# A change to a kernel

A Trainium2 kernel in raw Bass. Each change is traced through the code before it is run; then its result is given, and at the end why.

## The inputs

From the reference program:

~~~python
D_MODEL = 1024
BATCH = 1
SEQ = 256
DEPTH = 2
HEAD_DIM = 64
N_HEADS_A = 4
DIFF_DIM = HEAD_DIM // 2
N_HEADS_B = 4
N_HEADS_C = 4
N_HEADS_D = 4
BRANCH_WIDTH = 4 * HEAD_DIM
N_BRANCHES = 4
ROPE_THETA = 500000.0
ROPE_FRACTION = 4
Q_BLOCK = 128
DILATED_PATTERNS = ((128, 1), (512, 4), (2048, 16))
D_FF = 2048
CONV_WIDTH = 3
LN_EPS = 1e-5
DEEPNORM_ALPHA = (2.0 * DEPTH) ** 0.25
DEEPNORM_BETA = (8.0 * DEPTH) ** -0.25
kernel_name = 'hybrid_gated_parallel_mixers_deepnorm'
_drawn_inputs = setup_inputs
def setup_inputs(seed: int = 0) -> dict:
    key = jax.random.key(seed)
    ks = jax.random.split(key, 24)
    f32 = jnp.float32
    n = lambda k, shape: jax.random.normal(k, shape, dtype=f32)
    in_cols = 12 * BRANCH_WIDTH + N_HEADS_D + N_BRANCHES * D_MODEL
    x = n(ks[0], (BATCH, SEQ, D_MODEL))
    c = n(ks[1], (BATCH, D_MODEL))
    positions = (jnp.arange(SEQ, dtype=jnp.int32)[None, :]
                 + jax.random.randint(ks[2], (BATCH, 1), 0, 1024, dtype=jnp.int32))
    return {
        'x': x,
        'c': c,
        'positions': positions,
        'w_ada': n(ks[3], (DEPTH, D_MODEL, 6 * D_MODEL)) * D_MODEL ** -0.5,
        'b_ada': 0.02 * n(ks[4], (DEPTH, 6 * D_MODEL)),
        'w_in': n(ks[5], (DEPTH, D_MODEL, in_cols)) * D_MODEL ** -0.5,
        'lam_q1': 0.1 * n(ks[6], (DEPTH, DIFF_DIM)),
        'lam_k1': 0.1 * n(ks[7], (DEPTH, DIFF_DIM)),
        'lam_q2': 0.1 * n(ks[8], (DEPTH, DIFF_DIM)),
        'lam_k2': 0.1 * n(ks[9], (DEPTH, DIFF_DIM)),
        'subln_g': 1.0 + 0.02 * n(ks[10], (DEPTH, HEAD_DIM)),
        'forget_b': 4.0 + 0.5 * n(ks[11], (DEPTH, N_HEADS_D)),
        'w_branch': n(ks[12], (DEPTH, N_BRANCHES, BRANCH_WIDTH, D_MODEL)) * BRANCH_WIDTH ** -0.5,
        'w_o': n(ks[13], (DEPTH, D_MODEL, D_MODEL)) * D_MODEL ** -0.5 * DEEPNORM_BETA,
        'ln1_g': 1.0 + 0.02 * n(ks[14], (DEPTH, D_MODEL)),
        'ln1_b': 0.02 * n(ks[15], (DEPTH, D_MODEL)),
        'w_up': n(ks[16], (DEPTH, D_MODEL, 2 * D_FF)) * D_MODEL ** -0.5,
        'conv_w': n(ks[17], (DEPTH, CONV_WIDTH, 2 * D_FF)) * CONV_WIDTH ** -0.5,
        'conv_b': 0.02 * n(ks[18], (DEPTH, 2 * D_FF)),
        'w_down': n(ks[19], (DEPTH, D_FF, D_MODEL)) * D_FF ** -0.5 * DEEPNORM_BETA,
        'ln2_g': 1.0 + 0.02 * n(ks[20], (DEPTH, D_MODEL)),
        'ln2_b': 0.02 * n(ks[21], (DEPTH, D_MODEL)),
    }
def setup_inputs(seed=0):
    import zlib
    import numpy as np
    out = dict(_drawn_inputs(seed))
    spreads = {}
    factors = {'b_ada': 2.748,
     'lam_q1': 8.0,
     'lam_k1': 8.0,
     'lam_q2': 5.157,
     'lam_k2': 8.0,
     'subln_g': 22.23,
     'forget_b': 26.592,
     'conv_b': 7.64}
    for name, (base, spread) in spreads.items():
        noise = np.random.default_rng([zlib.crc32(name.encode()), seed]).standard_normal(out[name].shape)
        drawn = base * np.exp(spread * noise) if base else spread * noise
        out[name] = __import__('jax').numpy.asarray(drawn.astype(out[name].dtype))
    for name, factor in factors.items():
        out[name] = (out[name] * factor).astype(out[name].dtype)
    return out
~~~

## The kernel

This version passes the check below. Parts that the changes do not touch are left out, as marked.

~~~python
import math
from contextlib import ExitStack
import numpy as np
import concourse.bass as bass
from concourse import mybir
ALU = mybir.AluOpType
ACT = mybir.ActivationFunctionType
AX_X = mybir.AxisListType.X
F32 = mybir.dt.float32
F32R = mybir.dt.float32r
I32 = mybir.dt.int32
P = 128
D = 1024
SEQ = 256
DEPTH = 2
RB = SEQ // P
KT = D // P
DFF = 2048
FT = 2 * DFF // P
HD = 64
BW = 4 * HD
NBR = 4
EPS = 1e-5
# ... lines 24 to 26 left out
CA, CC = 4, 8
# ... lines 28 to 30 left out
UNITS = 60
U_IN, U_GATE, U_BR, U_O, U_UP, U_DOWN = 0, 12, 28, 32, 36, 52
IN_BLOCKS = [(2 * BW, "RT"), (4 * BW, "TR"), (8 * BW, "RT"), (10 * BW, "TR"), (0, "RR"), (6 * BW, "RR")]
O_ORDER = [(0, 0), (1, 0), (0, 1), (1, 1)]
# ... lines 35 to 41 stand in the diff
for _w in range(UNITS):
    STREAM.append(("w", _w))
    if _w - 2 in ADA_STEPS:
        STREAM.append(("ada", ADA_STEPS.index(_w - 2)))
NSTREAM = len(STREAM)
AT = {u: n for n, u in enumerate(STREAM)}
PRE_ADA = 8
assert NSTREAM % RAW == 0 and PRE_ADA % RAW == 0 and UNITS % SPLIT == 0
MM_GROUPS = [(u, 0) for u in range(1, 28, 2)] + [(28 + q, t) for q in range(4) for t in range(2)] \
    + [(34, 0), (35, 0)] + [(u, 0) for u in range(37, 52, 2)] + [(58, 0), (59, 0)]
NMM = len(MM_GROUPS)
# ... lines 53 to 59 stand in the diff
def small_bank_uses():
    uses = [("x", 0, j) for j in range(4)]
    for u in range(UNITS):
        i = score_head(u)
# ... lines 64 to 74 left out
SMALL = small_bank_uses()
NSMALL = len(SMALL)
S_AT = {k: n for n, k in enumerate(SMALL)}
PRE_SMALL = 6
assert NSMALL % 2 == 0
SCORES = [k for k in SMALL if k[0] == "s"]
K_AT = {k[1:]: n for n, k in enumerate(SCORES)}
NSC = len(SCORES)
PROBS = 5
def prob_slot(i, j):
# ... lines 85 to 90 stand in the diff
C_DIL = C_CAUSAL + 3 * P
C_NU = C_DIL + 3 * P
C_FREQ = C_NU + 2 * SEQ
C_LI = C_FREQ + CA + CC
NCONST = C_LI + 2 * DEPTH
# ... lines 96 to 125 left out
ONE = 1
class Own:
    def __init__(self, eng, sem, per_layer):
        self.eng, self.sem, self.per_layer = eng, sem, per_layer
        self.before, self.n, self.layer = 0, 0, 0
    def mark(self, ins):
        ins.then_inc(self.sem, 1)
        self.n += 1
        return self.n
    def after(self, n):
        self.eng.wait_ge(self.sem, self.layer * self.per_layer + (self.before + n))
    def link(self, ins):
        self.after(self.mark(ins))
    def enter(self, layer):
# ... lines 140 to 146 stand in the diff
        def sb(name, shape, dt=F32):
            return ctx.enter_context(nc.sbuf_tensor(name, shape, dt))
        def sem(name):
            return ctx.enter_context(nc.semaphore(name))
# ... lines 151 to 153 left out
        xr = sb("xr", [P, RB, D])
        h_hi = sb("h_hi", [P, KT, SEQ], F32R)
        h_lo = sb("h_lo", [P, KT, SEQ], F32R)
# ... lines 157 to 160 left out
        with ExitStack() as phase:
            def early(name, shape):
                return phase.enter_context(nc.sbuf_tensor(name, shape, F32))
# ... lines 164 to 170 left out
        act_lo = sb("act_lo", [P, 16, SEQ], F32R)
        v_a = sb("v_a", [P, RB, BW])
        v_c = sb("v_c", [P, RB, BW])
        v_of = {"A": v_a, "B": v_b, "C": v_c, "D": v_d}
        with ExitStack() as phase:
            h_f32 = phase.enter_context(nc.sbuf_tensor("h_f32", [P, KT, SEQ], F32))
# ... lines 177 to 182 stand in the diff
            y_a = phase.enter_context(nc.sbuf_tensor("y_a", [P, 4, SEQ], F32))
            y_g = phase.enter_context(nc.sbuf_tensor("y_g", [P, 4, SEQ], F32))
            th = phase.enter_context(nc.sbuf_tensor("th", [P, 4, SEQ], F32))
        with ExitStack() as phase:
            gated = phase.enter_context(nc.sbuf_tensor("gated", [P, 2, 4, SEQ], F32))
# ... lines 188 to 195 left out
        g_row = sb("g_row", [P, D])
        ln_g = sb("ln_g", [P, D])
        ln_b = sb("ln_b", [P, D])
        tab = sb("tab", [P, NCONST])
# ... lines 200 to 207 stand in the diff
        wf_hi = sb("wf_hi", [P, KT, 4], F32R)
        wf_lo = sb("wf_lo", [P, KT, 4], F32R)
        f_b = sb("f_b", [P, DEPTH, 4])
# ... lines 211 to 231 left out
        stats = sb("stats", [P, RB, 2, 6])
        mv = sb("mv", [P, RB, 2])
        ve = sb("ve", [P, 8])
        rstd = sb("rstd", [P, 8])
        nhalf = sb("nhalf", [P, 8])
        def psum(name):
            return ctx.enter_context(nc.psum_tensor(name, [P, 512], F32))
        mm = [ctx.enter_context(nc.psum_tensor(f"mm{i}", [P, 4, SEQ], F32)) for i in range(2)]
        small = [psum("small0"), psum("small1")]
        turn = psum("turn")
        ov = psum("ov")
        idn = tab[:, C_IDN:C_IDN + P]
# ... lines 244 to 246 left out
        mm_full = sem("mm_full")
        mm_free = [sem("mm_free0"), sem("mm_free1")]
        s_full = sem("s_full")
        s_free = [sem("s_free0"), sem("s_free1")]
        tr_full, tr_free = sem("tr_full"), sem("tr_free")
        ov_full, ov_free = sem("ov_full"), sem("ov_free")
        small_in, x_in = sem("small_in"), sem("x_in")
        cv_in, g_in, ln_in = sem("cv_in"), sem("g_in"), sem("ln_in")
        h_hi_ready, h_lo_ready = sem("h_hi_ready"), sem("h_lo_ready")
        rope_ready = sem("rope_ready")
        f_ready, lf_ready, wf_ready = sem("f_ready"), sem("lf_ready"), sem("wf_ready")
        z_ready, log_ready, la_ready = sem("z_ready"), sem("log_ready"), sem("la_ready")
        sm_ready, exp_ready = sem("sm_ready"), sem("exp_ready")
        mix_ready = sem("mix_ready")
        pt_ready, pv_done = sem("pt_ready"), sem("pv_done")
        o_ready = sem("o_ready")
        br_hi_ready, br_lo_ready = sem("br_hi_ready"), sem("br_lo_ready")
        gate_ready, merged_ready = sem("gate_ready"), sem("merged_ready")
        m_hi_ready, m_lo_ready = sem("m_hi_ready"), sem("m_lo_ready")
        half_ready, acc_ready, mod_ready = sem("half_ready"), sem("acc_ready"), sem("mod_ready")
        cv_ready, base_ready, conv_ready = sem("cv_ready"), sem("base_ready"), sem("conv_ready")
        tanh_ready, prod_ready = sem("tanh_ready"), sem("prod_ready")
# ... lines 269 to 277 stand in the diff
        ada_v, in_v, o_v, up_v, down_v = (ktiles(w) for w in (w_ada, w_in, w_o, w_up, w_down))
        br_v = w_branch.rearrange("l n (k p) d -> p (l n k) d", p=P)
        def wide(slot):
            return raw[:, slot, :].rearrange("p (k n) -> p k n", k=4)
        block = ctx.enter_context(nc.Block())
        @block.sync
        def _(sp):
            def slot_free(n, layer):
                if n < RAW:
                    sp.wait_ge(acc_ready, 2 + n // 2 + 1) if n % 2 else sp.wait_ge(half_ready, 2 + n // 2 + 1)
                    sp.wait_ge(lo_ready, layer * UNITS + ONE)
                    return
                kind, w = STREAM[n - RAW]
                if kind == "w":
                    sp.wait_ge(lo_ready, layer * UNITS + (ONE + w + 1))
                else:
                    sp.wait_ge(acc_ready if w % 2 else half_ready, layer * 12 + (4 + w // 2 + 1))
# ... lines 295 to 300 stand in the diff
                sp.dma_start(wide(a % RAW), ada_v[:, 4 * (a % 2):4 * (a % 2) + 4,
                                                  512 * (a // 2):512 * (a // 2) + 512]).then_inc(raw_in[a % RAW], 16)
            with sp.Fori(0, DEPTH) as l:
                k_d = [sp.snap(l * KT + 4 * i) for i in range(2)]
                k_f = [sp.snap(l * 2 * KT + 4 * i) for i in range(4)]
                for n, (kind, w) in enumerate(STREAM):
                    slot = n % RAW
                    dst = wide(slot)
                    if kind == "ada":
                        chunk, half = w // 4, w % 4
# ... lines 311 to 323 left out
                    elif w < U_UP:
                        ob, kb = O_ORDER[w - U_O]
                        src = o_v[:, bass.ds(k_d[kb], 4), 512 * ob:512 * ob + 512]
                    elif w < U_DOWN:
                        m = (w - U_UP) // 2
                        col = DFF * (m % 2) + 512 * (m // 2)
                        src = up_v[:, bass.ds(k_d[w % 2], 4), col:col + 512]
                    else:
                        ob, kb = DOWN_ORDER[w - U_DOWN]
                        src = down_v[:, bass.ds(k_f[kb], 4), 512 * ob:512 * ob + 512]
# ... lines 334 to 342 stand in the diff
            pool.dma_start(xr[:, :, :], x.rearrange("b (r p) d -> p (b r) d", p=P)).then_inc(x_in, 16)
            pool.dma_start(pos_i[:, :], positions.rearrange("b (r p) -> p (b r)", p=P),
                           allow_slow_non_contiguous=True).then_inc(x_in, 16)
            for i, v in enumerate((lam_q1, lam_k1, lam_q2, lam_k2)):
                pool.dma_start(lam_in[:, i, :, :], v.partition_broadcast(P)).then_inc(x_in, 16)
# ... lines 348 to 375 stand in the diff
            act.sem_inc(pt_ready, ONE)
            act.wait_ge(s_full, 1)
# ... lines 378 to 384 stand in the diff
            act.activation(sin_t[:, :, :], ang[:, :, :], ACT.Sin).then_inc(pre_act, 1)
            act.activation(cos_t[:, :, :], ang_c[:, :, :], ACT.Sin).then_inc(pre_act, 1)
            with act.Fori(0, DEPTH) as l:
                own.enter(l)
                def hi(w):
# ... lines 390 to 393 left out
                    act.wait_ge(mm_full if kind else unit_done, l * (NMM if kind else NPLAIN) + (ONE + n_done))
                    act.activation(w_hi[:, w % SPLIT, :], raw[:, s, :], ACT.Copy).then_inc(hi_ready, 1)
                def modulate(which):
                    act.wait_ge(mod_ready, l * 8 + (4 if which == 0 else 12))
                    for j in range(4):
                        k = S_AT[("x", which, j)]
# ... lines 400 to 415 stand in the diff
                    return mm[n % 2], mm_free[n % 2]
                def projections(b):
                    bank, free = mm_wait(2 * b + 1)
                    if b == 5:
                        act.wait_ge(s_full, l * NSMALL + (PRE_SMALL + S_AT[("qk", "A", 1)] + 1))
                    where = [(v_a, q_T[0]), (k_T[0], v_b), (v_c, q_T[1]), (k_T[1], v_d)]
                    for half in range(2):
                        src = bank[:, 2 * half:2 * half + 2, :]
                        if b < 4:
                            dst = where[b][half]
                            scale = 0.125 if dst in (q_T[0], q_T[1]) else 1.0
# ... lines 427 to 429 left out
                        own.mark(ins) if half == 0 else ins.then_inc(free, 1)
                def gate(g):
                    bank, free = mm_wait(U_GATE + 2 * g + 1)
                    act.activation(gates[:, g // 2, 4 * (g % 2):4 * (g % 2) + 4, :], bank[:, :, :], ACT.Tanh,
                                   scale=0.5).then_inc(free, 1)
# ... lines 435 to 464 left out
                def qk_T(b):
                    s = 0 if b == "A" else 1
                    for j in range(2):
# ... lines 468 to 470 left out
                        act.activation(dst[:, :, :], small[k % 2][:, :].rearrange("p (t q) -> p t q", t=2), ACT.Copy,
                                       scale=0.125 if (b, j) == ("C", 0) else 1.0).then_inc(s_free[k % 2], 1)
# ... lines 473 to 481 left out
                def conv_base(m):
                    bank, _ = mm_wait(U_UP + 2 * m + 1)
# ... lines 484 to 486 left out
                    for t in range(4):
                        f = 16 * (m % 2) + 4 * (m // 2) + t
                        act.activation(y[:, t, :], bank[:, t, :], ACT.Identity, bias=cv[:, 96 + f:97 + f],
                                       scale=cv[:, 64 + f:65 + f]).then_inc(base_ready, 1)
# ... lines 491 to 536 left out
        def _(dve):
# ... lines 538 to 540 left out
            def ada_unit(slot, half, buf):
                for k in range(4):
# ... lines 543 to 546 left out
                    else:
                        ins = dve.scalar_tensor_tensor(out=acc[:, buf, :], in0=wk, scalar=sc, in1=acc[:, buf, :],
# ... lines 549 to 551 left out
                    else:
                        ins.then_inc(acc_ready if half else half_ready, 1)
# ... lines 554 to 560 left out
            dve.wait_ge(s_free[0], 2)
            own.link(dve.tensor_scalar(sc_tmp[:, 1, :], sc_tmp[:, 1, :], 0.5, 0.5, ALU.mult, ALU.add))
            own.link(dve.tensor_tensor(sc_col[:, :], sc_tmp[:, 0, :], sc_tmp[:, 1, :], ALU.mult))
            for a in range(PRE_ADA):
                dve.wait_ge(raw_in[a % RAW], 16 * (a // RAW + 1))
                if a % 2 == 0 and a >= 4:
                    dve.wait_ge(s_full, 2 + a // 2 - 1)
                if a % 2:
# ... lines 569 to 575 stand in the diff
                ins = dve.tensor_reduce(lam_s[:, i, :], lam_in[:, 2 * i, :, :], AX_X, ALU.add)
                own.link(ins)
            dve.sem_inc(pre_dve, 1)
            own.link(dve.tensor_copy(pos_f[:, :], pos_i[:, :]))
            for r in range(RB):
                ins = dve.tensor_scalar(ang[:, r, :], tab[:, C_FREQ:C_FREQ + CA + CC], pos_f[:, r:r + 1], None, ALU.mult)
# ... lines 582 to 586 left out
            for bits in (5, 13, 21, 60):
                part = rest if bits == 60 else math.floor(rest * 2.0 ** bits) / 2.0 ** bits
# ... lines 589 to 600 left out
            for l0 in range(DEPTH):
                own.link(dve.tensor_scalar(sub_g[:, l0, :], sub_g[:, l0, :], tab[:, C_LI + DEPTH + l0:C_LI + DEPTH + l0 + 1],
                                           None, ALU.mult))
            dve.wait_ge(s_free[1], 2)
            for k in range(4):
                dve.wait_ge(s_full, 2 + k + 1)
                column(k, k // 2, k % 2, b_col[:, 4 * k:4 * k + 4]).then_inc(s_free[k % 2], 1)
# ... lines 608 to 614 stand in the diff
                def lo(w):
                    n = AT[("w", w)]
                    dve.wait_ge(hi_ready, l * UNITS + (w + 1))
                    dve.tensor_tensor(w_lo[:, w % SPLIT, :], raw[:, n % RAW, :], w_hi[:, w % SPLIT, :].bitcast(F32),
                                      ALU.subtract).then_inc(lo_ready, 1)
                def ada(a):
# ... lines 621 to 623 left out
                    if a % 2 == 0 and blk >= 2:
                        dve.wait_ge(s_full, l * NSMALL + (PRE_SMALL + S_AT[("ada", blk - 2, 0)] + 1))
# ... lines 626 to 628 left out
                def s_wait(key):
                    k = S_AT[key]
                    dve.wait_ge(s_full, l * NSMALL + (PRE_SMALL + k + 1))
                    return small[k % 2], s_free[k % 2]
                def ada_out(blk):
                    bank, free = s_wait(("ada", blk, 0))
                    chunk, half = blk // 2, blk % 2
                    if chunk in GATE_CHUNKS:
# ... lines 637 to 639 left out
                        dve.tensor_tensor(g, bank[:, :], g, ALU.add).then_inc(free, 1)
                        return
                    if chunk < NEXT_CHUNKS:
                        dst_row = chunk
                        b0 = (DEPTH - 1) * 48 + 8 * chunk + 4 * half
                        bias = b_col[:, b0:b0 + 4]
                    else:
# ... lines 647 to 663 stand in the diff
                                      fb_cur[:, :].unsqueeze(1).broadcast_to([P, RB, 4]), ALU.add).then_inc(f_ready, 1)
                    dve.wait_ge(f_ready, l + 1)
                    dve.sem_inc(tr_free, 1)
                def log_forget():
# ... lines 668 to 670 left out
                    dve.tensor_copy(lf_b[:, :, :], f_lf[:, :, :].rearrange("p r h -> p (r h)").unsqueeze(2)
                                    .broadcast_to([P, 8, P])).then_inc(lf_ready, 1)
# ... lines 673 to 675 left out
                def head_first(i):
                    b, h = HEADS[i]
                    for j in range(2 if b == "A" else 1):
                        k = K_AT[(i, j)]
                        bank, free = s_wait(("s", i, j))
# ... lines 681 to 688 left out
                        scale = 32.0 ** -0.5 if b == "A" else 1.0
# ... lines 690 to 731 left out
                def rope(b):
                    n, r0, half = (16, 0, CA) if b == "A" else (8, CA, CC)
# ... lines 734 to 744 left out
                    dve.tensor_tensor(x2, t[2], t[3], ALU.add).then_inc(rope_ready, 1)
                def branch_rows(o):
                    b = ORDER[o]
                    dve.wait_ge(ov_full, l * 4 + (o + 1))
                    if o >= 1:
                        dve.wait_ge(s_full, l * NSMALL + (PRE_SMALL + S_AT[("o", o - 1, 0)] + 1))
                    src = ov[:, :].rearrange("p (r h d) -> p r h d", r=RB, h=4)
                    if b in "CD":
                        ins = dve.tensor_tensor(o_rows[:, :, :, :], src,
# ... lines 754 to 757 left out
                    dve.sem_inc(ov_free, 1)
                    if b == "A":
                        own.link(dve.tensor_tensor(o_sq[:, :, :, :], o_rows[:, :, :, :], o_rows[:, :, :, :], ALU.mult))
                        own.link(dve.tensor_reduce(ve[:, 0:8].rearrange("p (r h) -> p r h", r=RB), o_sq[:, :, :, :],
# ... lines 762 to 768 stand in the diff
                            ALU.mult))
                        own.link(dve.tensor_tensor(
                            o_rows[:, :, :, :].rearrange("p r h d -> p (r h) d"),
                            o_rows[:, :, :, :].rearrange("p r h d -> p (r h) d"),
                            sub_cur[:, :].unsqueeze(1).broadcast_to([P, 8, HD]), ALU.mult))
                    dve.sem_inc(o_ready, 1)
                def branch_lo(o):
                    bank, free = s_wait(("o", o, 0))
                    n = "ABCD".index(ORDER[o])
                    dve.wait_ge(br_hi_ready, l * 4 + (o + 1))
                    dve.tensor_tensor(br_lo[:, 2 * n:2 * n + 2, :], bank[:, :].rearrange("p (t q) -> p t q", t=2),
                                      br_hi[:, 2 * n:2 * n + 2, :].bitcast(F32), ALU.subtract).then_inc(br_lo_ready, 1)
                    dve.wait_ge(br_lo_ready, l * 4 + (o + 1))
                    dve.sem_inc(free, 1)
                def merge(dt):
                    n = MM_AT[(U_BR + dt // 2, dt % 2)]
                    dve.wait_ge(mm_full, l * NMM + (ONE + n + 1))
                    g = gated[:, dt % 2, :, :]
                    if dt >= 2:
                        dve.wait_ge(m_lo_ready, l * KT + (dt - 1))
                    own.link(dve.scalar_tensor_tensor(out=g, in0=gates[:, :, dt, :], scalar=1.0, in1=mm[n % 2][:, :, :],
                                                      op0=ALU.add, op1=ALU.mult))
                    dve.sem_inc(mm_free[n % 2], 1)
                    own.link(dve.tensor_tensor(g[:, 0:2, :], g[:, 0:2, :], g[:, 2:4, :], ALU.add))
                    dve.tensor_tensor(g[:, 0, :], g[:, 0, :], g[:, 1, :], ALU.add).then_inc(merged_ready, 1)
                def merged_lo(dt):
                    dve.wait_ge(m_hi_ready, l * KT + (dt + 1))
# ... lines 796 to 830 stand in the diff
                    dve.wait_ge(base_ready, l * 32 + 4 * (m + 1))
                    for tap in (1, 0):
                        shift = 2 - tap
                        for t in range(4):
                            f = 16 * (m % 2) + 4 * (m // 2) + t
                            ins = dve.scalar_tensor_tensor(
# ... lines 837 to 840 left out
                    dve.sem_inc(mm_free[n % 2], 1)
# ... lines 842 to 845 left out
                def ffn_product():
                    dve.scalar_tensor_tensor(out=y_g[:, :, :], in0=y_a[:, :, :], scalar=0.5, in1=y_g[:, :, :],
                                             op0=ALU.mult, op1=ALU.mult).then_inc(prod_ready, 1)
                def ffn_lo(j):
                    dve.wait_ge(act_hi_ready, l * 4 + (j + 1))
                    dve.tensor_tensor(act_lo[:, 4 * j:4 * j + 4, :], y_g[:, :, :],
# ... lines 852 to 858 stand in the diff
                dve.tensor_copy(lam_cur[:, :], lam_n[:, bass.ds(l, 1)])
# ... lines 860 to 865 stand in the diff
                        lo(s + 1)
                    if U_UP + 3 <= s <= U_DOWN + 1 and s % 2:
                        m = (s - U_UP - 3) // 2
                        (ffn_lo if m % 2 else ffn_a)(m // 2)
                    if s in ADA_STEPS:
# ... lines 871 to 887 left out
                    if U_BR < s <= U_BR + 4:
                        dt = 2 * (s - U_BR - 1)
                        merge(dt)
# ... lines 891 to 901 stand in the diff
                        conv_taps(m)
                        if m % 2:
# ... lines 904 to 924 stand in the diff
                ins.then_inc(s_full, 1)
            for k in range(4):
                pe.wait_ge(acc_ready, k + 1)
                pe.wait_ge(s_free[k % 2], k // 2 + 2)
                ada_columns(small[k % 2], k % 2)
            pe.wait_ge(x_in, 16 * 9)
            with pe.Fori(0, DEPTH) as l:
                def s_take(key):
                    k = S_AT[key]
# ... lines 934 to 944 stand in the diff
                        ins.then_inc(s_full, 1)
                def mm_take(n):
                    pe.wait_ge(mm_free[n % 2], l * (NMM // 2) + (n // 2 + 1))
                    return mm[n % 2]
                def passes(out, stat, mov, first, last):
# ... lines 950 to 954 left out
                def take_unit(w):
                    pe.wait_ge(hi_ready, l * UNITS + (w + 1))
                    pe.wait_ge(lo_ready, l * UNITS + (ONE + w + 1))
                    return w % SPLIT
                def features_or_rows(w, group, form, src, kh):
                    s = take_unit(w)
                    bank = mm_take(group) if kh == 0 else mm[group % 2]
                    hi, lo = (t[:, s, :].rearrange("p (k n) -> p k n", k=4) for t in (w_hi, w_lo))
# ... lines 963 to 975 left out
                    ins.then_inc(mm_full if kh == 1 else unit_done, 1)
                def rows(w, group, src, k0, first, last):
                    s = take_unit(w)
                    bank = mm_take(group) if first else mm[group % 2]
                    out = bank[:, :, :].rearrange("p (r a) q -> p r (a q)", r=RB)
                    hi, lo = (t[:, s, :].rearrange("p (k n) -> p k n", k=4) for t in (w_hi, w_lo))
                    for r in range(RB):
                        for kk in range(4):
# ... lines 984 to 989 stand in the diff
                    hi, lo = (t[:, s, :].rearrange("p (k n) -> p k n", k=8) for t in (w_hi, w_lo))
                    for t in range(2):
                        n = MM_AT[(w, t)]
                        bank = mm_take(n)
# ... lines 994 to 999 left out
                        ins.then_inc(mm_full, 1)
# ... lines 1001 to 1008 left out
                def scores(i):
# ... lines 1010 to 1019 left out
                    for j in range(2 if b == "A" else 1):
                        bank = s_take(("s", i, j))
# ... lines 1022 to 1024 left out
                        p0, ft = dd * (hh % per), hh // per
# ... lines 1026 to 1051 left out
                def weigh(i):
# ... lines 1053 to 1058 left out
                    cols = slice(HD * h, HD * h + HD)
# ... lines 1060 to 1066 left out
                def turn_qk(b):
                    pe.wait_ge(rope_ready, l * 2 + (1 if b == "A" else 2))
                    for j in range(2):
                        bank = s_take(("qk", b, j))
# ... lines 1071 to 1161 left out
~~~

## The check

Each version is built for the chip and then run in the instruction-level simulator with its race detector on. The run must end, and the outputs must be finite and agree with the reference within bounds. A version can fail by a data race, a semaphore race, a deadlock, NaN or inf, wrong values, a read of memory that it has not written, or a refusal by the build. The simulator fills memory that was never written with NaN and refuses most reads of bytes that still belong to an earlier tile. The race detector takes semaphore waits and drains, with what follows from them, as order. Queue order serves between TensorE's matmuls and transposes, except in the row-tile case below; on another engine it does not order a compute instruction's write after an earlier compute instruction's read, whatever the distance. It also counts as data races, when nothing orders them, two engines on one PSUM bank and 32-partition quadrant, reads included; two matmuls from different row tiles of one tiling mode into one bank and quadrant; and two Pool instructions in which different Q7 cores both read or both write the same 16 partitions, the cores being counted from each operand's start partition. A wait on an engine's compute instruction covers its earlier compute instructions. Most reads of SBUF or PSUM bytes last written under another tensor's name are refused, padding included.

## Change 1, to the kernel above

~~~diff
--- before.py
+++ after.py
@@ -35,7 +35,7 @@
 DOWN_ORDER = [(0, 0), (0, 1), (0, 2), (1, 0), (1, 1), (1, 2), (0, 3), (1, 3)]
 ORDER = "BDAC"
 HEADS = [(b, h) for b in ORDER for h in range(4)]
-ADA_STEPS = [2, 3, 4, 6, 8, 9, 10, 12, 13, 18, 19, 20, 21, 23, 24, 25, 27, 28, 29, 31, 39, 43, 47, 51]
+ADA_STEPS = [2, 3, 4, 5, 6, 8, 10, 11, 12, 13, 16, 18, 19, 20, 21, 23, 24, 25, 27, 28, 39, 43, 47, 51]
 NEXT_CHUNKS = 2
 GATE_CHUNKS = (2, 5)
 STREAM = []
@@ -53,7 +53,7 @@
 MM_AT = {g: n for n, g in enumerate(MM_GROUPS)}
 assert NMM % 2 == 0
 QK_AFTER = {11: "A", 16: "C"}
-OT_AFTER = {14: 0, 18: 1, 22: 2, 25: 3}
+OT_AFTER = {14: 0, 18: 1, 22: 2, 26: 3}
 ADA_AFTER = {ADA_STEPS[2 * i + 1] + 1: i for i in range(12)}
 def score_head(u):
     return u - 5 if 5 <= u < 21 else None
@@ -85,6 +85,7 @@
     return i % 4 if j == 0 else 4
 TR = [("cv", 0), ("f", 0)] + [("p", i) for i in range(16)]
 NTR = len(TR)
+LN_COL = 6 * DEPTH * KT
 C_IDN = 0
 C_STRICT = C_IDN + P
 C_CAUSAL = C_STRICT + 3 * P
@@ -140,7 +141,7 @@
         self.before, self.n, self.layer = self.n, 0, layer
     def leave(self):
         assert self.n == self.per_layer, (self.sem, self.n)
-ACT_OWN, DVE_OWN = 24, 216
+ACT_OWN, DVE_OWN = 16, 246
 def build(nc, x, c, positions, w_ada, b_ada, w_in, lam_q1, lam_k1, lam_q2, lam_k2, subln_g, forget_b, w_branch, w_o,
           ln1_g, ln1_b, w_up, conv_w, conv_b, w_down, ln2_g, ln2_b, table, out):
     with ExitStack() as ctx:
@@ -177,6 +178,7 @@
         with ExitStack() as phase:
             c_rows = phase.enter_context(nc.sbuf_tensor("c_rows", [8, P], F32))
             b_rows = phase.enter_context(nc.sbuf_tensor("b_rows", [96, P], F32))
+            ln_rows = phase.enter_context(nc.sbuf_tensor("ln_rows", [4 * DEPTH * KT, P], F32))
             lam_in = phase.enter_context(nc.sbuf_tensor("lam_in", [P, 4, DEPTH, 32], F32))
             ang_k = phase.enter_context(nc.sbuf_tensor("ang_k", [P, RB, CA + CC], F32))
         with ExitStack() as phase:
@@ -200,8 +202,9 @@
         ones = sb("ones", [P, SEQ])
         sc_col = sb("sc_col", [P, KT])
         sc_tmp = sb("sc_tmp", [P, 2, KT])
-        b_col = sb("b_col", [P, 96])
+        b_col = sb("b_col", [P, LN_COL + 4 * DEPTH * KT])
         mod = sb("mod", [P, 4, KT])
+        mod_t = sb("mod_t", [P, 4])
         cv_rows = sb("cv_rows", [P, P])
         cv = sb("cv", [P, P])
         wf = sb("wf", [P, DEPTH * KT, 4])
@@ -269,9 +272,12 @@
         act_hi_ready, act_lo_ready = sem("act_hi_ready"), sem("act_lo_ready")
         var_ready, rstd_ready = sem("var_ready"), sem("rstd_ready")
         x_done = sem("x_done")
+        row0_full = sem("row0_full")
+        affine_done, out_ready = sem("affine_done"), sem("out_ready")
+        last_done = sem("last_done")
         pre_act, pre_dve, pre_pe = sem("pre_act"), sem("pre_dve"), sem("pre_pe")
         act_own, dve_own = sem("act_own"), sem("dve_own")
-        seen_sp, seen_dve = sem("seen_sp"), sem("seen_dve")
+        seen_sp, seen_dve, seen_pool = sem("seen_sp"), sem("seen_dve"), sem("seen_pool")
         nhalf_ready, out_done = sem("nhalf_ready"), sem("out_done")
         def ktiles(w):
             return w.rearrange("l (k p) n -> p (l k) n", p=P)
@@ -295,6 +301,9 @@
             sp.dma_start(tab[:, :], table).then_inc(small_in, 16)
             sp.dma_start(c_rows[:, :], c.rearrange("b (k p) -> (b k) p", p=P)).then_inc(small_in, 16)
             sp.dma_start(b_rows[:, :], b_ada.rearrange("l (k p) -> (l k) p", p=P)).then_inc(small_in, 16)
+            for i, v in enumerate((ln1_g, ln1_b, ln2_g, ln2_b)):
+                sp.dma_start(ln_rows[DEPTH * KT * i:DEPTH * KT * (i + 1), :],
+                             v.rearrange("l (k p) -> (l k) p", p=P)).then_inc(small_in, 16)
             for a in range(PRE_ADA):
                 if a >= RAW:
                     sp.wait_ge(acc_ready if a % 2 else half_ready, (a - RAW) // 2 + 1)
@@ -334,9 +343,10 @@
                     slot_free(n, l)
                     sp.sem_inc(seen_sp, 1)
                     sp.dma_start(dst, src).then_inc(raw_in[slot], 16)
-            sp.wait_ge(x_done, ONE + 2 * DEPTH)
-            sp.dma_start(out.rearrange("b (r p) d -> p (b r) d", p=P), xr[:, :, :]).then_inc(out_done, 16)
-            sp.wait_ge(out_done, 16)
+            for r in range(RB):
+                sp.wait_ge(out_ready, r + 1)
+                sp.dma_start(out.rearrange("b (r p) d -> p (b r) d", p=P)[:, r, :], xr[:, r, :]).then_inc(out_done, 16)
+            sp.wait_ge(out_done, 16 * RB)
         @block.gpsimd
         def _(pool):
             pool.memset(nhalf[:, :], -0.5).then_inc(nhalf_ready, 1)
@@ -348,28 +358,38 @@
             pool.dma_start(sub_g[:, :, :], subln_g.partition_broadcast(P)).then_inc(x_in, 16)
             pool.dma_start(f_b[:, :, :], forget_b.partition_broadcast(P)).then_inc(x_in, 16)
             pool.dma_start(wf[:, :, :], in_v[:, :, 12 * BW:12 * BW + 4]).then_inc(x_in, 16)
+            pool.memset(ln_g[:, :], 1.0).then_inc(ln_in, 16)
+            pool.memset(ln_b[:, :], 0.0).then_inc(ln_in, 16)
             pool.wait_ge(nhalf_ready, 1)
-            def power(layer, k, n):
-                pool.wait_ge(var_ready, layer * 3 + (k + 1))
-                pool.tensor_tensor(rstd[:, 0:n], ve[:, 0:n], nhalf[:, 0:n], ALU.pow).then_inc(rstd_ready, 1)
+            def power(layer, k, lo, n):
+                pool.wait_ge(var_ready, layer * 5 + (k + 1))
+                pool.tensor_tensor(rstd[:, lo:lo + n], ve[:, lo:lo + n], nhalf[:, 0:n], ALU.pow).then_inc(rstd_ready, 1)
             def row(t, layer, lo, n):
                 return t[bass.ds(layer, 1), lo:lo + n].rearrange("l n -> (l n)").partition_broadcast(P)
             with pool.Fori(0, DEPTH) as l:
-                pool.wait_ge(x_done, l * 2 + ONE)
+                pool.wait_ge(x_done, l * 4 + 2)
+                pool.sem_inc(seen_pool, 1)
                 pool.dma_start(cv_rows[0:96, :], conv_w.rearrange("l t (k p) -> (l t k) p", p=P)[
                     bass.ds(l * 96, 96), :]).then_inc(cv_in, 16)
                 pool.dma_start(cv_rows[96:128, :], conv_b.rearrange("l (k p) -> (l k) p", p=P)[
                     bass.ds(l * 32, 32), :]).then_inc(cv_in, 16)
                 pool.dma_start(g_row[:, :], row(b_ada, l, 2 * D, D)).then_inc(g_in, 16)
+                pool.wait_ge(affine_done, l * 2 + 1)
+                pool.sem_inc(seen_pool, 1)
                 pool.dma_start(ln_g[:, :], row(ln1_g, l, 0, D)).then_inc(ln_in, 16)
                 pool.dma_start(ln_b[:, :], row(ln1_b, l, 0, D)).then_inc(ln_in, 16)
-                power(l, 0, 8)
-                power(l, 1, 2)
-                pool.wait_ge(x_done, l * 2 + (ONE + 1))
+                power(l, 0, 0, 8)
+                power(l, 1, 0, 1)
+                power(l, 2, 1, 1)
+                pool.wait_ge(x_done, l * 4 + 4)
+                pool.sem_inc(seen_pool, 1)
                 pool.dma_start(g_row[:, :], row(b_ada, l, 5 * D, D)).then_inc(g_in, 16)
+                pool.wait_ge(affine_done, l * 2 + 2)
+                pool.sem_inc(seen_pool, 1)
                 pool.dma_start(ln_g[:, :], row(ln2_g, l, 0, D)).then_inc(ln_in, 16)
                 pool.dma_start(ln_b[:, :], row(ln2_b, l, 0, D)).then_inc(ln_in, 16)
-                power(l, 2, 2)
+                power(l, 3, 0, 1)
+                power(l, 4, 1, 1)
         @block.scalar
         def _(act):
             own = Own(act, act_own, ACT_OWN)
@@ -378,7 +398,7 @@
             act.activation(sc_tmp[:, 0, :], small[0][:, 0:KT], ACT.Copy).then_inc(pre_act, 1)
             act.activation(sc_tmp[:, 1, :], small[0][:, 0:KT], ACT.Tanh, scale=0.5).then_inc(s_free[0], 1)
             act.wait_ge(s_full, 2)
-            act.activation(b_col[:, :], small[1][:, 0:96], ACT.Copy).then_inc(s_free[1], 1)
+            act.activation(b_col[:, :], small[1][:, 0:LN_COL + 4 * DEPTH * KT], ACT.Copy).then_inc(s_free[1], 1)
             act.wait_ge(pre_dve, 1)
             act.activation(lam_s[:, :, :], lam_s[:, :, :], ACT.Exp).then_inc(pre_act, 1)
             act.wait_ge(pre_dve, 2)
@@ -400,16 +420,10 @@
                         act.wait_ge(s_full, l * NSMALL + (PRE_SMALL + k + 1))
                         for t in range(2):
                             ft = 2 * j + t
-                            last = act.activation(h_f32[:, ft, :], small[k % 2][:, SEQ * t:SEQ * t + SEQ], ACT.Identity,
-                                                  bias=mod[:, 2 * which, ft:ft + 1],
-                                                  scale=mod[:, 2 * which + 1, ft:ft + 1])
-                            if t == 0:
-                                own.mark(last)
-                        last.then_inc(s_free[k % 2], 1)
-                        own.after(own.n)
-                        act.wait_ge(s_free[k % 2], l * (NSMALL // 2) + (PRE_SMALL // 2 + k // 2 + 2))
-                        act.activation(h_hi[:, 2 * j:2 * j + 2, :], h_f32[:, 2 * j:2 * j + 2, :],
-                                       ACT.Copy).then_inc(h_hi_ready, 1)
+                            ins = act.activation(h_hi[:, ft, :], small[k % 2][:, SEQ * t:SEQ * t + SEQ], ACT.Identity,
+                                                 bias=mod[:, 2 * which, ft:ft + 1],
+                                                 scale=mod[:, 2 * which + 1, ft:ft + 1])
+                        ins.then_inc(h_hi_ready, 1)
                 def mm_wait(u, t=0):
                     n = MM_AT[(u, t)]
                     act.wait_ge(mm_full, l * NMM + (ONE + n + 1))
@@ -569,7 +583,7 @@
                     dve.wait_ge(half_ready, a // 2 + 1)
                 ada_unit(a % RAW, a % 2, (a // 2) % 2)
             dve.wait_ge(x_in, 16 * 9)
-            dve.wait_ge(small_in, 48)
+            dve.wait_ge(small_in, 16 * 7)
             for i in range(2):
                 own.link(dve.tensor_tensor(lam_in[:, 2 * i, :, :], lam_in[:, 2 * i, :, :], lam_in[:, 2 * i + 1, :, :],
                                            ALU.mult))
@@ -608,7 +622,7 @@
             dve.wait_ge(s_free[0], 4)
             dve.wait_ge(s_free[1], 4)
             dve.sem_inc(mod_ready, 4)
-            dve.sem_inc(x_done, ONE)
+            dve.sem_inc(x_done, RB)
             dve.wait_ge(pre_act, 4)
             with dve.Fori(0, DEPTH) as l:
                 own.enter(l)
@@ -647,17 +661,30 @@
                         dst_row = chunk - 1
                         bias = b_col[:, bass.ds(l * 48 + (8 * chunk + 4 * half), 4)]
                     own.link(column(S_AT[("ada", blk, 0)], dst_row, half, bias))
+                    if dst_row % 2:
+                        cols = slice(4 * half, 4 * half + 4)
+                        scale, shift = mod[:, dst_row, cols], mod[:, dst_row - 1, cols]
+                        g, b = (b_col[:, bass.ds(l * KT + (LN_COL + DEPTH * KT * (i + (2 if dst_row == 1 else 0))
+                                                           + 4 * half), 4)] for i in range(2))
+                        own.link(dve.tensor_tensor(mod_t[:, :], scale, b, ALU.mult))
+                        own.link(dve.tensor_tensor(shift, shift, mod_t[:, :], ALU.add))
+                        own.link(dve.tensor_tensor(scale, scale, g, ALU.mult))
                     dve.sem_inc(free, 1)
                     dve.sem_inc(mod_ready, 1)
-                def h_lows():
-                    def run(which):
-                        for j in range(4):
-                            dve.wait_ge(h_hi_ready, l * 8 + (4 * which + j + 1))
-                            dve.tensor_tensor(h_lo[:, 2 * j:2 * j + 2, :], h_f32[:, 2 * j:2 * j + 2, :],
-                                              h_hi[:, 2 * j:2 * j + 2, :].bitcast(F32), ALU.subtract)\
-                                .then_inc(h_lo_ready, 1)
-                    return run
-                h_low = h_lows()
+                def h_low(which):
+                    for j in range(4):
+                        bank, free = s_wait(("x", which, j))
+                        for t in range(2):
+                            ft = 2 * j + t
+                            ins = dve.tensor_scalar(h_f32[:, ft, :], bank[:, SEQ * t:SEQ * t + SEQ],
+                                                    mod[:, 2 * which + 1, ft:ft + 1], mod[:, 2 * which, ft:ft + 1],
+                                                    ALU.mult, ALU.add)
+                        own.link(ins)
+                        dve.wait_ge(h_hi_ready, l * 8 + (4 * which + j + 1))
+                        dve.sem_inc(free, 1)
+                        dve.tensor_tensor(h_lo[:, 2 * j:2 * j + 2, :], h_f32[:, 2 * j:2 * j + 2, :],
+                                          h_hi[:, 2 * j:2 * j + 2, :].bitcast(F32), ALU.subtract)\
+                            .then_inc(h_lo_ready, 1)
                 def forget_logits():
                     dve.wait_ge(tr_full, l * NTR + 2)
                     dve.tensor_tensor(f_v[:, :, :], turn[:, 0:8].rearrange("p (r h) -> p r h", r=RB),
@@ -762,7 +789,7 @@
                                                    AX_X, ALU.add))
                         own.link(dve.tensor_scalar(ve[:, 0:8], ve[:, 0:8], 1.0 / HD, EPS, ALU.mult, ALU.add))
                         dve.sem_inc(var_ready, 1)
-                        dve.wait_ge(rstd_ready, l * 3 + 1)
+                        dve.wait_ge(rstd_ready, l * 5 + 1)
                         own.link(dve.tensor_tensor(
                             o_rows[:, :, :, :], o_rows[:, :, :, :],
                             rstd[:, 0:8].rearrange("p (r h) -> p r h", r=RB).unsqueeze(3).broadcast_to([P, RB, 4, HD]),
@@ -796,35 +823,38 @@
                     dve.scalar_tensor_tensor(out=h_lo[:, dt, :], in0=gated[:, dt % 2, 0, :], scalar=0.5,
                                              in1=h_hi[:, dt, :].bitcast(F32), op0=ALU.mult, op1=ALU.subtract)\
                         .then_inc(m_lo_ready, 1)
-                def residual(u, ob):
+                def residual(which, ob, r):
+                    u = (U_O + 2, U_DOWN + 6)[which] + ob
                     n = MM_AT[(u, 0)]
-                    dve.wait_ge(mm_full, l * NMM + (ONE + n + 1))
-                    bank = mm[n % 2][:, :, :].rearrange("p (r a) q -> p r (a q)", r=RB)
-                    t = gated[:, 0, :, :].rearrange("p (r a) q -> p r (a q)", r=RB)
-                    xs = xr[:, :, 512 * ob:512 * ob + 512]
+                    if r == 0:
+                        dve.wait_ge(row0_full, l * 4 + (2 * which + ob + 1))
+                    else:
+                        dve.wait_ge(mm_full, l * NMM + (ONE + n + 1))
+                    bank = mm[n % 2][:, :, :].rearrange("p (r a) q -> p r (a q)", r=RB)[:, r, :]
+                    t = gated[:, 0, :, :].rearrange("p (r a) q -> p r (a q)", r=RB)[:, r, :]
+                    xs = xr[:, r, 512 * ob:512 * ob + 512]
                     dve.wait_ge(m_lo_ready, l * KT + KT)
-                    own.link(dve.tensor_tensor(t, bank, g_row[:, 512 * ob:512 * ob + 512].unsqueeze(1)
-                                               .broadcast_to([P, RB, 512]), ALU.mult))
-                    dve.sem_inc(mm_free[n % 2], 1)
+                    own.link(dve.tensor_tensor(t, bank, g_row[:, 512 * ob:512 * ob + 512], ALU.mult))
+                    if r == RB - 1:
+                        dve.sem_inc(mm_free[n % 2], 1)
                     own.link(dve.scalar_tensor_tensor(out=xs, in0=xs, scalar=ALPHA, in1=t, op0=ALU.mult, op1=ALU.add))
-                    for r in range(RB):
-                        ins = dve.bn_stats(stats[:, r, ob, :], xs[:, r, :])
-                    own.link(ins)
-                def layer_norm(which):
+                    own.link(dve.bn_stats(stats[:, r, ob, :], xs))
+                def layer_norm(which, r):
                     dve.sem_inc(seen_dve, 1)
-                    for r in range(RB):
-                        ins = dve.bn_aggr(mv[:, r, :], stats[:, r, :, :].rearrange("p a b -> p (a b)"))
-                    own.link(ins)
-                    dve.tensor_scalar(ve[:, 0:2], mv[:, :, 1], EPS, None, ALU.add).then_inc(var_ready, 1)
-                    dve.wait_ge(rstd_ready, l * 3 + (which + 2))
-                    dve.wait_ge(ln_in, l * 64 + 32 * (which + 1))
-                    for r in range(RB):
-                        own.link(dve.tensor_scalar(xr[:, r, :], xr[:, r, :], mv[:, r, 0:1], rstd[:, r:r + 1],
-                                                   ALU.subtract, ALU.mult))
-                    for t, op in ((ln_g, ALU.mult), (ln_b, ALU.add)):
-                        own.link(dve.tensor_tensor(xr[:, :, :], xr[:, :, :],
-                                                   t[:, :].unsqueeze(1).broadcast_to([P, RB, D]), op))
-                    dve.sem_inc(x_done, 1)
+                    own.link(dve.bn_aggr(mv[:, r, :], stats[:, r, :, :].rearrange("p a b -> p (a b)")))
+                    dve.tensor_scalar(ve[:, r:r + 1], mv[:, r, 1:2], EPS, None, ALU.add).then_inc(var_ready, 1)
+                    dve.wait_ge(rstd_ready, l * 5 + (2 * which + r + 2))
+                    dve.tensor_scalar(xr[:, r, :], xr[:, r, :], mv[:, r, 0:1], rstd[:, r:r + 1],
+                                      ALU.subtract, ALU.mult).then_inc(x_done, 1)
+                def affine(which, part):
+                    if part == 0:
+                        dve.wait_ge(x_done, l * 4 + (2 * which + 2))
+                        dve.wait_ge(ln_in, l * 64 + 32 * (which + 1))
+                    t, op = ((ln_g, ALU.mult), (ln_b, ALU.add))[part]
+                    own.link(dve.tensor_tensor(xr[:, :, :], xr[:, :, :],
+                                               t[:, :].unsqueeze(1).broadcast_to([P, RB, D]), op))
+                    if part == 1:
+                        dve.sem_inc(affine_done, 1)
                 def conv_taps(m):
                     n = MM_AT[(U_UP + 2 * m + 1, 0)]
                     bank, y = mm[n % 2], (y_a, y_g)[m % 2]
@@ -852,7 +882,6 @@
                                       act_hi[:, 4 * j:4 * j + 4, :].bitcast(F32), ALU.subtract)\
                         .then_inc(act_lo_ready, 1)
                 lo(0)
-                lo(1)
                 own.link(dve.tensor_copy(wf_hi[:, :, :], wf[:, bass.ds(l * KT, KT), :]))
                 dve.tensor_tensor(wf_lo[:, :, :], wf[:, bass.ds(l * KT, KT), :], wf_hi[:, :, :].bitcast(F32),
                                   ALU.subtract).then_inc(wf_ready, 1)
@@ -860,6 +889,7 @@
                 dve.tensor_copy(sub_cur[:, :].unsqueeze(1), sub_g[:, bass.ds(l, 1), :])
                 own.link(dve.tensor_copy(fb_cur[:, :].unsqueeze(1), f_b[:, bass.ds(l, 1), :]))
                 h_low(0)
+                lo(1)
                 lo(2)
                 for s in range(2, UNITS + 1):
                     if s + 1 < UNITS:
@@ -891,11 +921,18 @@
                         merge(dt + 1)
                         merged_lo(dt)
                         merged_lo(dt + 1)
-                    if s == U_O + 3:
-                        residual(U_O + 2, 0)
-                    if s == U_O + 4:
-                        residual(U_O + 3, 1)
-                        layer_norm(0)
+                    if s in (7, 9):
+                        affine(0, (s - 7) // 2)
+                    if s in (U_DOWN + 4, U_DOWN + 5):
+                        affine(1, s - U_DOWN - 4)
+                    for which, first in ((0, U_O + 3), (1, U_DOWN + 7)):
+                        for r in range(RB):
+                            if s == first:
+                                residual(which, 0, r)
+                            if s == first + 1:
+                                residual(which, 1, r)
+                                layer_norm(which, r)
+                    if s == U_UP:
                         h_low(1)
                     if U_UP + 2 <= s <= U_DOWN and s % 2 == 0:
                         m = (s - U_UP) // 2 - 1
@@ -904,21 +941,24 @@
                             ffn_product()
                         else:
                             dve.sem_inc(conv_ready, 1)
-                    if s == U_DOWN + 7:
-                        residual(U_DOWN + 6, 0)
-                    if s == U_DOWN + 8:
-                        residual(U_DOWN + 7, 1)
-                        layer_norm(1)
                 own.leave()
+            dve.wait_ge(x_done, RB + 4 * DEPTH)
+            dve.wait_ge(ln_in, DEPTH * 64 + 32)
+            for r in range(RB):
+                dve.tensor_tensor(xr[:, r, :], xr[:, r, :], ln_g[:, :], ALU.mult).then_inc(last_done, 1)
+                dve.wait_ge(last_done, r + 1)
+                dve.tensor_tensor(xr[:, r, :], xr[:, r, :], ln_b[:, :], ALU.add).then_inc(out_ready, 1)
         @block.tensor
         def _(pe):
             for s in (*mm_free, *s_free, ov_free, mm_full, unit_done):
                 pe.sem_inc(s, 1)
-            pe.wait_ge(small_in, 48)
+            pe.wait_ge(small_in, 16 * 7)
             pe.wait_ge(s_free[0], 1)
             pe.transpose(small[0][:, 0:8], c_rows[:, :], idn[0:8, 0:8]).then_inc(s_full, 1)
             pe.wait_ge(s_free[1], 1)
-            pe.transpose(small[1][:, 0:96], b_rows[:, :], idn[0:96, 0:96]).then_inc(s_full, 1)
+            pe.transpose(small[1][:, 0:LN_COL], b_rows[:, :], idn[0:LN_COL, 0:LN_COL])
+            pe.transpose(small[1][:, LN_COL:LN_COL + 4 * DEPTH * KT], ln_rows[:, :],
+                         idn[0:4 * DEPTH * KT, 0:4 * DEPTH * KT]).then_inc(s_full, 1)
             def ada_columns(bank, buf):
                 for t in range(4):
                     ins = pe.matmul(bank[:, t:t + 1], acc[:, buf, P * t:P * t + P], ones[:, 0:1], start=True, stop=True)
@@ -934,11 +974,11 @@
                     pe.wait_ge(s_free[k % 2], l * (NSMALL // 2) + (PRE_SMALL // 2 + k // 2 + 1))
                     return small[k % 2]
                 def turn_x(which):
-                    pe.wait_ge(x_done, l * 2 + (ONE + which))
                     for j in range(4):
                         bank = s_take(("x", which, j))
-                        for t in range(2):
-                            for r in range(RB):
+                        for r in range(RB):
+                            pe.wait_ge(x_done, l * 4 + (2 * which + r + 1))
+                            for t in range(2):
                                 ft = 2 * j + t
                                 ins = pe.transpose(bank[:, SEQ * t + P * r:SEQ * t + P * r + P],
                                                    xr[:, r, P * ft:P * ft + P], idn)
@@ -984,6 +1024,8 @@
                             k = k0 + kk
                             ins = passes(out[:, r, :], tuple(a[:, k, P * r:P * r + P] for a in src),
                                          (hi[:, kk, :], lo[:, kk, :]), first=first and kk == 0, last=last and kk == 3)
+                        if last and r == 0:
+                            ins.then_inc(row0_full, 1)
                     ins.then_inc(mm_full if last else unit_done, 1)
                 def branches(w):
                     s = take_unit(w)
~~~

### Trace

1. The hunks in order.
 - `ADA_STEPS` and `OT_AFTER` move steps. The list still has 24 entries.
 - `LN_COL` = 96. `ACT_OWN` goes 24→16 and `DVE_OWN` goes 216→246.
 - `ln_rows` [64,128] is new in the phase that holds `c_rows`. `b_col` grows to 160 columns, and `mod_t` [P,4] is new.
 - New semaphores are `row0_full`, `affine_done`, `out_ready`, `last_done` and `seen_pool`.
 - SP: four more loads on `small_in`, and the output leaves by row block.
 - Pool: `ln_g` and `ln_b` are memset first. Their loads wait on `affine_done`, and `power` is split by row (5 per layer).
 - ACT: `modulate` writes `h_hi` directly from `small[k % 2]`. It no longer touches `h_f32` or `s_free`.
 - DVE: `ada_out` folds the LN gains into `mod`. `h_low` reads the PSUM bank itself and writes `h_f32`. `residual` and `layer_norm` work by row, and `affine` is separate and late.
 - PE: a second transpose goes into `small[1]`, `turn_x` waits by row, and `rows` increments `row0_full`.

2. Do the two assertion counts hold? On ACT, `own.mark(last)` ran once per j, so 4 × 2 = 8 calls vanish and 24−8 = 16. On DVE, three new links on each of four odd-row blocks add 12. `h_low` adds 8. `residual` goes from 3×4 to 3×8, adding 12. The LN had 5×2 = 10 links and now has 4 for `bn_aggr` plus 4 for `affine`, a change of −2. The total is 216+30 = 246, so `own.leave()` holds.

3. Does the preamble transpose work? `b_rows` (96 rows) goes to columns 0:96 and `ln_rows` (64 rows) to columns 96:160. Both start at SBUF partition 0 and lie inside the 512-column bank. The identities are 96×96 and 64×64. The second start clears bits and not data, as the Trainium skill's PSUM page has it. The 7 loads on `small_in` match `16 * 7`. Both operands start at row 0, on one engine, so queue order serves.

4. Are `ln_in` values unique? The memsets give 32. Layer 0 `affine(0, 0)` waits for 32. After `affine_done` = 1 the ln1 loads bring 64, and `affine(1, 0)` waits for 64. Then `affine_done` = 2 leads to 96, and layer 1 waits 96 and 128. The final wait `DEPTH * 64 + 32` = 160 matches the last pair. Each pair of loads is gated by the `affine_done` of the previous use, so no early increment can fill a wait.

5. `x_done`: the preamble adds 2. In layer 0, `turn_x(0)` waits 1 and 2, layer_norm 0 makes 3 and 4, and `turn_x(1)` waits 3 and 4. `affine(1, 0)` waits 4, and layer_norm 1 makes 5 and 6. Layer 1 `turn_x(0)` waits 5 and 6. The last value is 10 = `RB + 4 * DEPTH`. Could `affine` overwrite `xr` while PE still transposes it? DVE has passed `s_wait(("x", which, 3))` in `h_low` before `affine` runs, and that covers every transpose.

6. Is the folded arithmetic right? `h = scale*(g*xn + b) + shift` needs `shift += scale*b` and then `scale *= g`. The code does this in that order, with a link after each. Row 1 picks ln2 (index +2) of layer l, for the next layer. Row 3 picks ln1. Shift blocks 0,1 and 6,7 precede scale blocks 2,3 and 8,9. Block 9 is handed over at key 28+1 = 29, before `h_low(1)` at s = 36. Layer 0 starts from raw x with no fold, and its first `affine` multiplies by 1 and adds 0. The body of `column` is left out, so its +1 is not visible.

7. `row0_full`: `rows` signals once per final unit, four per layer, matching `l * 4 + (2 * which + ob + 1)`. Does DVE reading row 0 share a bank with PE writing row 1? `mm` is [P,4,256] fp32, 4 KiB. Row r covers 512 floats, exactly one 2 KiB bank each. They are different banks, so this closes.

8. `h_f32` shares bytes with `c_rows`, `y_a`/`y_g` and `gated`. DVE is now its writer. In layer 0, the PE reads of `c_rows` precede the `("x", 0, 0)` bank that DVE waits for. In layer 1, the ACT reads of `y_g` precede `act_hi_ready`, waited in `ffn_lo`. Its `gated` accesses in `residual` are linked. No overlap stays open here.

9. Next, who touches the x banks? Take layer 0, which = 0, j = 0, with k = `S_AT[("x", 0, 0)]` = 0 and bank `small[0]`. PE fills it and increments `s_full` to `PRE_SMALL + 1` = 7.
 - ACT: `act.wait_ge(s_full, l * NSMALL + (PRE_SMALL + k + 1))` passes at 7, then two `act.activation(h_hi[:, ft, :], small[k % 2][...])` read columns 0:256 and 256:512. Only the second signals `h_hi_ready`.
 - DVE: `bank, free = s_wait(("x", which, j))` passes at the same 7, then two `dve.tensor_scalar(h_f32[:, ft, :], bank[...])` read the same columns on all 128 partitions.
 
 Is either held for the other? DVE's `dve.wait_ge(h_hi_ready, l * 8 + (4 * which + j + 1))` stands after `own.link(ins)`, so after its reads of the bank. ACT waits on `mod_ready` and `s_full` only, and neither speaks of DVE's reads. `mod_ready` was raised before the loop.

10. Could an earlier wait order them by chance? DVE runs `lo(0)` and the `wf` and `lam_cur` copies first. `lo(0)` waits for `hi_ready` 1, an ACT increment for unit 0. Where `modulate` stands relative to `hi(0)` on ACT is left out. For j = 1 the bank is `small[1]`: DVE has passed `h_hi_ready` 1 only, while ACT signals 2 after its j = 1 reads. ACT's j = 1 reads wait for nothing from DVE. No `hi_ready` wait lies between j = 0 and j = 3 on DVE. So at least j = 1, 2 and 3 have the two engines reading one bank and all four quadrants unordered. `free` protects only PE's next write.

11. Do simultaneous reads count? The Trainium skill's PSUM page says ScalarE and VectorE reading one bank and quadrant together is a collision, reads against reads included, and the check names reads too. In the removed version, ACT alone read the bank and `h_low` worked from SBUF. `branch_lo` does read an ACT-shared bank, but only after `dve.wait_ge(br_hi_ready, ...)`. The new `h_low` has no such wait in front of its read.

12. The remaining places. The output stage multiplies, waits for `last_done` r+1, adds, and then signals `out_ready` before each DMA. `power` counts 5 per layer, and `rstd_ready` waits are 1, 2, 3, 4 and 5. `rstd[:, 0:8]` is read before `var_ready` 2 is signalled. None of these fails.

13. Weighing: the counts, operands, folded algebra and `ln_in` chain hold. The unordered ACT and DVE reads of `small[k % 2]` arise at the first modulation of layer 0 and recur in every x block. No printed wait orders them, whatever the timing. The forecast is a PSUM bank conflict reported as a data race, before any value is compared.

Verdict before the run: it fails with a data race (chance of passing: 5 in 100).

### Result

The version failed with a data race.

~~~text
PsumBankConflict: PSUM bank conflict (core 0): DVE READ(small0) and the earlier Activation READ(small0) both use PSUM bank 4, partitions 0-31, and nothing orders them: the earlier instruction is Activation instruction #11 and engine DVE is only synchronized with Activation instructions through #7.
Prior Instruction I-939 : ACT Activation out=[dt.float32r@h_hi_set+256:[[2048, 128], [1, 256]]] in=[dt.float32@small0_set+256:[[512, 128], [1, 256]], dt.float32@mod_set+1:[[32, 128], [1, 1]], dt.float32@mod_set+9:[[32, 128], [1, 1]], 0] func=ActivationFunctionType.Identity  update:S[h_hi_ready]++1
Current Instruction I-1874 : DVE TensorScalarPtr wait:S[s_full]>=R[DVE_tmp_1871] out=[dt.float32@h_f32_set:[[2048, 128], [1, 256]]] in=[dt.float32@small0_set:[[512, 128], [1, 256]], dt.float32@mod_set+8:[[32, 128], [1, 1]], dt.float32@mod_set:[[32, 128], [1, 1]]] op0=AluOpType.mult reverse0=False op1=AluOpType.add reverse1=False apply_transpose=False is_tensor_scalar_addr=False is_scalar_tensor_tensor=False is_tensor_tensor_scan=False negate_second_output=False 
~~~

## Trying a fix

Step 9 found this fault. The DVE READ(small0) is `h_low`'s first `dve.tensor_scalar`; Activation instruction #11, I-939, is `modulate`'s t = 1 read at +256. Synchronization through #7 leaves #11 open, so j = 0 races too. The existing `h_hi_ready` wait must precede DVE's reads.

~~~diff
--- before.py
+++ after.py
@@ -675,4 +675,5 @@
                     for j in range(4):
                         bank, free = s_wait(("x", which, j))
+                        dve.wait_ge(h_hi_ready, l * 8 + (4 * which + j + 1))
                         for t in range(2):
                             ft = 2 * j + t
@@ -681,5 +682,4 @@
                                                     ALU.mult, ALU.add)
                         own.link(ins)
-                        dve.wait_ge(h_hi_ready, l * 8 + (4 * which + j + 1))
                         dve.sem_inc(free, 1)
                         dve.tensor_tensor(h_lo[:, 2 * j:2 * j + 2, :], h_f32[:, 2 * j:2 * j + 2, :],
~~~

The second ACT read of each x bank raises `h_hi_ready`, and waiting for it covers the first read as well, so both precede DVE's reads. `free` still follows the linked DVE reads, which keeps PE away. ACT waits for no DVE step of the same j, so no cycle appears. No link, semaphore count or space changes. The remaining risk is a second fault in the rescheduled steps, whose left-out parts cannot be checked. Chance of passing: 86 in 100.

The patched version stopped with an error in the simulator.

~~~text
RuntimeError: Attempt to update semaphore #121 ln_in in software dma but it must start at 0 and instead its value is 32
~~~

### A second try, on top of the first

The PSUM conflict is gone, and another fault that it hid now shows. The message names `ln_in`, semaphore #121, with value 32 at a software DMA. The change put `then_inc(ln_in, 16)` on the two `pool.memset` calls, 16 + 16 = 32, ahead of the first `ln1_g` load. The Trainium skill's page on DMA bandwidth and descriptors asks for 0 at the first DMA use, so step 4 missed this rule. `nhalf_ready` can count the memsets, to 3. The loads alone then reach 32, 64, 96 and 128: `affine(1, 0)` needs `l * 64 + 32`, and `affine(0, 0)` of the next layer needs this layer's `l * 64 + 64`. Waiting for that at the layer's end avoids a zero wait in layer 0. The final wait for 160 becomes 128. Other printed DMA semaphores show no such early increment.

~~~diff
--- before.py
+++ after.py
@@ -359,7 +359,7 @@
             pool.dma_start(f_b[:, :, :], forget_b.partition_broadcast(P)).then_inc(x_in, 16)
             pool.dma_start(wf[:, :, :], in_v[:, :, 12 * BW:12 * BW + 4]).then_inc(x_in, 16)
-            pool.memset(ln_g[:, :], 1.0).then_inc(ln_in, 16)
-            pool.memset(ln_b[:, :], 0.0).then_inc(ln_in, 16)
-            pool.wait_ge(nhalf_ready, 1)
+            pool.memset(ln_g[:, :], 1.0).then_inc(nhalf_ready, 1)
+            pool.memset(ln_b[:, :], 0.0).then_inc(nhalf_ready, 1)
+            pool.wait_ge(nhalf_ready, 3)
             def power(layer, k, lo, n):
                 pool.wait_ge(var_ready, layer * 5 + (k + 1))
@@ -625,4 +625,5 @@
             dve.sem_inc(x_done, RB)
             dve.wait_ge(pre_act, 4)
+            dve.wait_ge(nhalf_ready, 3)
             with dve.Fori(0, DEPTH) as l:
                 own.enter(l)
@@ -850,5 +851,6 @@
                     if part == 0:
                         dve.wait_ge(x_done, l * 4 + (2 * which + 2))
-                        dve.wait_ge(ln_in, l * 64 + 32 * (which + 1))
+                        if which == 1:
+                            dve.wait_ge(ln_in, l * 64 + 32)
                     t, op = ((ln_g, ALU.mult), (ln_b, ALU.add))[part]
                     own.link(dve.tensor_tensor(xr[:, :, :], xr[:, :, :],
@@ -942,7 +944,8 @@
                         else:
                             dve.sem_inc(conv_ready, 1)
+                dve.wait_ge(ln_in, l * 64 + 64)
                 own.leave()
             dve.wait_ge(x_done, RB + 4 * DEPTH)
-            dve.wait_ge(ln_in, DEPTH * 64 + 32)
+            dve.wait_ge(ln_in, DEPTH * 64)
             for r in range(RB):
                 dve.tensor_tensor(xr[:, r, :], xr[:, r, :], ln_g[:, :], ALU.mult).then_inc(last_done, 1)
~~~

`ln_in` is 0 until the first load. Each `affine` still follows its memset or its pair of loads, and each next pair still waits for `affine_done`, so no early increment fills a wait. The loads awaited at a layer's end need only that layer's second `affine_done`, raised at s = 57, so no cycle arises. The chief risk is another hidden fault in the moved steps, since the simulator stopped early in layer 0. Chance of passing: 77 in 100.

The patched version passed the check.

The last run confirms both repairs together under the check; the patched version was not run on a chip. The patch cures both faults and keeps the direct `h_hi` write. It gives up the overlap of the two engines' reads of the same x bank. The `ln_in` wait at the layer's end is earlier than `affine(0, 0)` needs it, which is more order than required; that placement was not tested alone.

## Why change 1 failed

The Trainium skill's PSUM page decides the first fault: ScalarE and VectorE reads of one bank and quadrant that overlap raise `PSUM_COLLISION`, mostly with wrong data. Before the change ACT alone read the x banks, and `h_low` worked from SBUF behind `h_hi_ready`. A chip is therefore harmed whenever the two reads overlap; this kernel was not run on one.

The second fault falls under a rule of the skill's DMA page: a DMA's semaphore should be dedicated and must be 0 at its first DMA use. Before the change only loads raised `ln_in`. The cure leaves it to the loads again and counts the memsets elsewhere.

The trace in hindsight. The forecast of a data race was right. Step 9 decided it by setting both engines' waits side by side at `s_full` 7, and step 11 supplied the read-against-read rule. The recount agrees: 24 − 8 = 16, and 216 + 12 + 8 + 12 − 2 = 246. The final `x_done` is 2 + 8 = 10.

Step 10 left j = 0 open because the place of `modulate` relative to `hi(0)` is not printed. The message settles that j = 0 is unordered too. Step 8 rested partly on unprinted phase layout and on left-out ACT lines, and step 6 on the left-out body of `column`.

The trace named no second fault, and one was there. Step 4 counted `ln_in` correctly, to 2 × 64 + 32 = 160, but did not ask what value the semaphore holds when the first load uses it. Step 13 was therefore wrong to say that the `ln_in` chain holds. In the patched version the loads alone bring it to 128.

To carry over. When work moves so that two engines access one PSUM bank and 32-partition quadrant, two reads included, check that waits, directly or through a chain, order one access after the other; a shared wait on the producer and a joint release to the next writer do not. When something other than a DMA is to raise the semaphore of a software DMA (one issued from GpSimd), give it another semaphore: a software DMA's semaphore should be dedicated, and it must be 0 at the first DMA that uses it.
